# A change to a kernel

A Trainium2 kernel in raw Bass. Each change is traced through the code before it is run; then its result is given, and at the end why.

## The inputs

From the reference program:

~~~python
D_MODEL = 1024
BATCH = 1
SEQ = 1024
DEPTH = 1
DEC_BATCH = 8
DEC_SEQ = 1
PAST_LEN = 4096
PAGE_SIZE = 128
ATTN_WIDTH = D_MODEL // 2
POOL_WIDTH = D_MODEL - ATTN_WIDTH
N_HEADS = 8
HEAD_DIM = ATTN_WIDTH // N_HEADS
POOL_WINDOWS = (2, 4, 8, 16)
N_POOL_GROUPS = len(POOL_WINDOWS)
POOL_GROUP_DIM = POOL_WIDTH // N_POOL_GROUPS
POOL_STATE_LEN = max(POOL_WINDOWS) - 1
D_FF = -(-8 * D_MODEL // 768) * 256
IN_COLS = 3 * ATTN_WIDTH + N_HEADS + POOL_WIDTH
QBLOCK = 128
DEEPNORM_ALPHA = (2.0 * DEPTH) ** 0.25
DEEPNORM_BETA = (8.0 * DEPTH) ** -0.25
LN_EPS = 1e-5
NEG_INF = -1e30
kernel_name = "hymba_fox_poolformer_deepnorm_step"
~~~

The reference program's inputs, by name, type and shape:

~~~text
x_prompt: float32 [1, 1024, 1024]
x_sample: float32 [8, 1, 1024]
cache_k: float32 [1, 320, 128, 8, 64]
cache_v: float32 [1, 320, 128, 8, 64]
cache_logf: float32 [1, 320, 128, 8]
state_pool: float32 [1, 8, 15, 512]
page_table: int32 [8, 32]
w_in: float32 [1, 1024, 2056]
b_f: float32 [1, 8]
w_pool: float32 [1, 4, 128, 128]
pool_scale: float32 [1, 512]
w_o: float32 [1, 1024, 1024]
ln1_g: float32 [1, 1024]
ln1_b: float32 [1, 1024]
w_gate: float32 [1, 1024, 2816]
w_up: float32 [1, 1024, 2816]
w_down: float32 [1, 2816, 1024]
ln2_g: float32 [1, 1024]
ln2_b: float32 [1, 1024]
~~~

## The kernel

This version passes the check below. Parts that the changes do not touch are left out, as marked.

~~~python
from contextlib import ExitStack
import numpy as np
import concourse.bass as bass
from concourse import mybir
F32 = mybir.dt.float32
F32R = mybir.dt.float32r
I32 = mybir.dt.int32
U32 = mybir.dt.uint32
ALU = mybir.AluOpType
ACT = mybir.ActivationFunctionType
AX = mybir.AxisListType
P = 128
D = 1024
KC = D // P
ROWS = 1024
RT = ROWS // P
NB = 8
H = 8
HD = 64
AW = H * HD
PAIRS = H // 2
STEPS = 2 * RT
# ... lines 23 to 25 left out
CH = 4
NCH = NPAGE // CH
KP = 2
NKP = NPAGE // KP
KS = 3
KE = 4
NE = 2
EARLY = NE * NKP
POOL_PAGES = 320
DFF = 2816
FT = DFF // P
SCALE = HD ** -0.5
# ... lines 38 to 42 left out
WS = 3
# ... lines 44 to 49 left out
TILES = list(range(3 * PAIRS)) + [3 * PAIRS + g for g in reversed(range(GROUPS))]
CATORDER = (0, 1, 2, 7, 6, 5, 3, 4)
SLOTS = PAIRS * STEPS
def product_steps():
    share = [RT + 4 - s % RT for s in range(STEPS) for _ in range(2)]
    chunks, last = {}, {}
    for p in range(PAIRS):
        positions = range(3 * p + 3, 3 * p + 6) if p + 1 < PAIRS else range(3 * PAIRS, NWT)
        steps = [(n, m, k) for n in positions for m in range(3) for k in range(KC)]
        at = 0
        for c in range(2 * STEPS):
# ... lines 61 to 64 left out
            at = to
# ... lines 66 to 116 left out
def parts(kind, g):
# ... lines 118 to 145 left out
        self.eng, self.sem, self.n = eng, sem, 0
# ... lines 147 to 150 left out
def numbered(names):
    return {name: n for n, name in enumerate(names)}
def build(nc, t):
    ctx = ExitStack()
    with ctx:
        def sb(name, shape, dt=F32):
            return ctx.enter_context(nc.sbuf_tensor(name, shape, dt))
        def sem(name):
            return ctx.enter_context(nc.semaphore(name))
        XH = sb("XH", [P, KC, XW], F32R)
        XL = sb("XL", [P, KC, XW], F32R)
        WR = sb("WR", [P, WS, D])
        WH = sb("WH", [P, WS, D], F32R)
# ... lines 164 to 169 stand in the diff
        causalR = sb("causalR", [P, P], F32R)
        blkmask = sb("blkmask_sb", [P, H])
# ... lines 172 to 184 left out
        CS = sb("CS", [P, KC, NB])
        LNEW = sb("LNEW", [NB, NB, H])
# ... lines 187 to 193 stand in the diff
        dg = sb("dg", [H, H])
        rden = sb("rden", [P, 1])
# ... lines 196 to 205 left out
        PSM = ctx.enter_context(nc.psum_tensor("PSM", [P, 8, HALF], F32))
# ... lines 207 to 217 left out
        def output_weights(m):
# ... lines 219 to 221 left out
            else:
                part = (WH, WL) if m in (0, 3) else (R2, R2)
                at = 2 * (m in (1, 4))
# ... lines 225 to 238 left out
        TB = PSM[:, 4:6, :].rearrange("p a n -> p (a n)")
        OB = PSM[:, 6, :]
        B7 = PSM[:, 7, :]
        causal = GB[:].rearrange("p t h -> p (t h)")[:, 0:P]
        sc = SC[:].rearrange("p t h -> p (t h)")
        xs_raw, wf_raw = sc[:, 2 * KC * NB:3 * KC * NB], sc[:, 3 * KC * NB:]
# ... lines 245 to 256 stand in the diff
        fz, fa, fb, fnf = (AR[0:H, n * 1040:n * 1040 + FRW] for n in range(4))
# ... lines 258 to 264 stand in the diff
        EARLY_SCORES = [PR[:], PDN[:].rearrange("p a q n -> p (a q n)").rearrange("p (t h) -> p t h", h=H)]
        WIN_AT = (8 * D + 8, 9 * D + 16)
        SN = AR[0:NB, 2 * D:2 * D + NWT * P]
        UN = WR[0:STATE, 2, AW:D]
        PROD = WR[32:32 + NB, 2, AW:D]
        XR = AR[:, 4 * D:8 * D].rearrange("p (i n) -> p i n", i=HRT)
        WP = QB[:].rearrange("p (g n) -> p g n", g=GROUPS)
        STT = WR[0:NB * STATE, 2, 0:AW]
# ... lines 273 to 275 left out
        SS = gb[:, 96:128].rearrange("p (g n) -> p g n", g=GROUPS)
        SD = gb[:, 128:160].rearrange("p (g n) -> p g n", g=GROUPS)
# ... lines 278 to 283 stand in the diff
            return dst[:, m * TH:min((m + 1) * TH, ROWS)]
        KR = [AR[:, n * D:(n + 1) * D] for n in range(KS)]
        LATE_SCORES = AR[:, KS * D:(KS + 1) * D].rearrange("p (b t h) -> p b t h", b=4, t=NPAGE)
        def scores_of(b):
            return SC[:] if b < NE or b == NE + 4 else LATE_SCORES[:, (b - NE) % 5 % 4]
        VR = [AR[:, n * 2 * D:(n + 1) * 2 * D] for n in (2, 3)]
        LG, LB = AR[:, 8 * D:9 * D], AR[:, 9 * D:10 * D]
        GU = AR[:, 8 * D:9 * D]
        AM = AR[:, 9 * D:9 * D + AW]
        VS = AR[:, 9 * D + AW:10 * D]
# ... lines 294 to 296 left out
        xs1, xs2 = AR[0:NB, 6 * D:7 * D], AR[0:NB, 7 * D:8 * D]
        svec = AR[0:NB, 9 * D:10 * D]
# ... lines 299 to 302 left out
        def slots():
            return [(x, *divmod(x, STEPS)) for x in range(SLOTS + 2)]
        order, torder = ["F"], ["F", ("kn", 0)]
        for x, p, s in slots():
# ... lines 307 to 319 stand in the diff
        def raw_slot(e):
            return e % WS if e < KC + 2 * WS else 0
# ... lines 322 to 331 left out
        tb_full, tb_free = sem("tb_full"), sem("tb_free")
        ob_full, ob_free = sem("ob_full"), sem("ob_free")
        dve_chain, pool_chain = sem("dve_chain"), sem("pool_chain")
        f_z, f_t, f_u, f_l, f_done = (sem("f_" + n) for n in ("z", "t", "u", "l", "done"))
        negF_st, g_st, misc_st = sem("negF_st"), sem("g_st"), sem("misc_st")
        nf_ld = [sem("nf_ld0"), sem("nf_ld1")]
# ... lines 338 to 343 stand in the diff
        cat_hi, cat_lo = sem("cat_hi"), sem("cat_lo")
        wo_ld, wo_hi, wo_lo = sem("wo_ld"), sem("wo_hi"), sem("wo_lo")
# ... lines 346 to 353 left out
        ke_ld = [sem(f"ke_ld{n}") for n in range(KE)]
        qw_ld = [sem("qw_ld0"), sem("qw_ld1")]
        qw_used, q_st, sc_st, sc_ld = (sem(n) for n in ("qw_used", "q_st", "sc_st", "sc_ld"))
        v_ld = [sem("v_ld0"), sem("v_ld1")]
        k_mul, k_red, v_used, bank6_zero = sem("k_mul"), sem("k_red"), sem("v_used"), sem("bank6_zero")
# ... lines 359 to 364 left out
        e_ld, e_cs, e_gs, e_g1, e_sum, e_var, e_sd, e_rs, e_x1, e_t, e_xt, e_vec_ld = (
            sem("e_" + n) for n in ("ld", "cs", "gs", "g1", "sum", "var", "sd", "rs", "x1", "t", "xt", "vec_ld"))
# ... lines 367 to 369 left out
        def _(sp):
# ... lines 371 to 379 left out
            for dst, src in ((xs_raw, t["xsT"]), (wf_raw, t["wf"])):
                sp.dma_start(dst, src).then_inc(xswf_ld, 16)
            def entry(e):
# ... lines 383 to 385 left out
                if e == 1 or e > KC:
                    src = t["w_in"][TILES[0 if e == 1 else e - KC]]
                else:
                    src = t["xT"][:, max(0, e - 1), :]
                sp.dma_start(WR[:, raw_slot(e), :], src).then_inc(raw_ld[raw_slot(e)], 16)
            def row_bias(p, hh):
                sp.dma_start(NF[hh], negF_d[2 * p + hh:2 * p + hh + 1, :].to_broadcast([P, ROWS])).then_inc(nf_ld[hh], 16)
            for e in range(WS):
                entry(e)
            for dst, src in ((bfc[:], t["bf"]), (scanmask, t["scanmask"]), (cum, t["cum"]),
                             (ident[:], t["ident"]), (causal, t["causal"]), (psc[:], t["pscale"]),
                             (gumask[:], t["gumask"]), (page[:], t["page"]), (LNEW[:], t["newmask"]), (blkmask[:], t["blkmask"])):
                sp.dma_start(dst, src).then_inc(small_ld, 16)
            def query_weights(p):
                if p == 0:
                    sp.wait_ge(ent_lo, KC + WS + 1)
                elif p == 1:
                    sp.wait_ge(ent_lo, KC + 2 * WS)
                elif p == 2:
                    sp.wait_ge(qw_used, 1)
                else:
                    sp.wait_ge(ob_full, O["q", 0] + 1)
                sp.dma_start(KE_SLOTS[2 + p % 2], t["w_in"][3 * p]).then_inc(qw_ld[p % 2], 16)
            def early_keys(n):
                if n >= KE:
                    pages(n, KE_SLOTS, n % KE, t["cache_k"], ke_ld, k_red, n - KE + 1)
                else:
                    pages(n, KE_SLOTS, n, t["cache_k"], ke_ld)
            def early_scores(b):
                sp.wait_ge(k_red, NKP * (b + 1))
                sp.dma_start(SC_d[b].rearrange("p (t h) -> p t h", h=H), EARLY_SCORES[b % 2]).then_inc(sc_st, 16)
            def queries(b):
                if b >= 1:
                    sp.wait_ge(k_mul, NKP * b)
                sp.dma_start(QB[:], q_d[b:b + 1, :].to_broadcast([P, AW])).then_inc(qb_ld, 16)
# ... lines 421 to 423 left out
            for hh in range(2):
                row_bias(0, hh)
# ... lines 426 to 429 left out
            for dst, src in ((RC, t["rcnt"]), (SEL, t["sel"])):
                sp.dma_start(dst, src).then_inc(mix_ld, 16)
            query_weights(2)
            query_weights(3)
            for x, p, s in slots():
                if x == 6:
                    sp.wait_ge(tb_full, T["g", 1] + 1)
                    early_keys(0)
                    early_keys(1)
                    sp.wait_ge(ob_free, O["q", 1] + 1)
                    sp.dma_start(q_d, QB[0:NB, :]).then_inc(q_st, 16)
                    sp.wait_ge(qw_used, 2)
                    early_keys(2)
                    early_keys(3)
                    sp.wait_ge(q_st, 16)
                    queries(0)
                for n in range(2 * WS + 1, NWT):
                    if ENTRY[n - 1] + 2 == x:
                        entry(KC + n)
# ... lines 449 to 454 left out
                for n in range(KE, EARLY):
                    if ERED[n - KE] == x:
# ... lines 457 to 461 left out
                if x == ERED[-1] + 1:
                    early_scores(NE - 1)
                    sp.wait_ge(k_mul, EARLY)
                    sp.dma_start(WP, t["w_pool"]).then_inc(mix_ld, 16)
            def output_load_raw(m):
                if m >= 1:
                    sp.wait_ge(wo_lo, m)
                sp.dma_start(WR[:, 0:2, :].rearrange("p a n -> p (a n)"), t["w_o4"][OCHUNK[m]]).then_inc(wo_ld, 16)
# ... lines 470 to 474 left out
            def weight_tile(e):
# ... lines 476 to 478 left out
                sp.dma_start(WR[:, raw_weight(e), :], weight_source(kind, f)).then_inc(ffn_ld[raw_weight(e)], 16)
            sp.wait_ge(ent_lo, KC + NWT)
            sp.wait_ge(k_red, EARLY)
            output_load_raw(0)
            sp.dma_start(STT, t["state"]).then_inc(stt_ld, 16)
            output_load_raw(1)
# ... lines 485 to 492 stand in the diff
            sp.wait_ge(sn_st, 16 * 3)
            sp.wait_ge(ob_free, O["sw"] + 1)
            sp.wait_ge(tb_free, T["un"] + 1)
# ... lines 496 to 498 left out
            sp.wait_ge(g_st, 16 * NB)
# ... lines 500 to 503 left out
            sp.dma_start(LG, t["ln1_g"].to_broadcast([P, D])).then_inc(ln1_ld, 16)
            sp.dma_start(LB, t["ln1_b"].to_broadcast([P, D])).then_inc(ln1_ld, 16)
            sp.wait_ge(cat_lo, 2 * KC)
            for i in range(HRT, RT):
                sp.dma_start(ACC[:, i, :], t["x"][i * P:(i + 1) * P, :]).then_inc(x_ld, 16)
# ... lines 509 to 523 left out
            def stream_tile(n):
                if n < 2:
                    sp.wait_ge(k_red, NB * NKP)
# ... lines 527 to 598 left out
        def _(pool):
            link = Chain(pool, pool_chain)
# ... lines 601 to 655 left out
            for g in reversed(range(GROUPS)):
# ... lines 657 to 662 left out
                at = WIN_AT[0]
                link(pool.tensor_copy(AR[:, at:at + 1], u[:, 0:1]))
                ins = pool.tensor_tensor(AR[:, at + 1:at + ROWS], u[:, 1:], u[:, 0:ROWS - 1], ALU.add)
                for n in range(1, g + 1):
                    link(ins)
                    src, dst = WIN_AT[(n + 1) % 2], WIN_AT[n % 2]
# ... lines 669 to 675 left out
            for c, dst in ((1, t["k_s"]), (2, t["v_s"])):
                pool.dma_start(dst.rearrange("b (p n) -> b p n", p=PAIRS), qkv[:, c]).then_inc(sn_st, 16)
            pool.dma_start(t["p_s"][:, STATE - 1, :], SN[:, 3 * PAIRS * P:]).then_inc(sn_st, 16)
            def rest(e):
# ... lines 680 to 682 left out
                pool.tensor_tensor(lo, WR[:, raw_weight(e), :], hi.bitcast(F32), ALU.subtract).then_inc(ffn_lo, 1)
# ... lines 684 to 696 left out
            for i in range(RT - 1):
# ... lines 698 to 700 left out
                pool.tensor_tensor(ACC[:, i, :], ACC[:, i, :], LB2, ALU.add).then_inc(n2_b, 1)
        @block.scalar
        def _(act):
            def entry_hi(e):
                act.wait_ge(raw_ld[raw_slot(e)], raw_count(e))
                if e == 1 or e > KC:
# ... lines 707 to 709 left out
                    dst = WH[:, tile_slot(n), :]
                else:
                    dst = XH[:, max(0, e - 1), 0:ROWS]
                act.copy(dst, WR[:, raw_slot(e), :]).then_inc(ent_hi, 1)
            def keep(n, m):
# ... lines 715 to 717 left out
                elif 3 <= n < 3 * PAIRS:
                    kind, p = n % 3, n // 3
                    if kind == 0:
                        act.wait_ge(conv_lo, 6 * (p - 1) + 4)
                    elif kind == 2:
                        act.wait_ge(tb_full, T["vn", p - 1] + 1)
# ... lines 724 to 737 stand in the diff
                    act.copy(SST[:, TILES[n], :], third(n, m)[:, LASTW:])
                    act.copy(raw_product(n, m), third(n, m)[:, 0:LASTW]).then_inc(pt_free, 1)
            def query_hi(p, hh):
                a = slice(64 * hh, 64 * hh + 64)
                act.wait_ge(pt_free, 9 * p + 3)
                if p >= 1:
                    act.wait_ge(s_full, U["s", STEPS * (p - 1) + RT * hh + RT - 1] + 1)
                act.copy(R2[a, 3 * hh, :], QX[a, :]).then_inc(conv_hi, 1)
            def key_hi(p, hh, n):
                a, b = slice(64 * hh, 64 * hh + 64), slice(64 - 64 * hh, 128 - 64 * hh)
                act.wait_ge(pt_free, 9 * p + 6)
                if p >= 1:
# ... lines 750 to 757 stand in the diff
                act.wait_ge(tb_full, T["kn", p] + 1)
                if p >= 1:
# ... lines 760 to 772 stand in the diff
                    act.wait_ge(pt_full, 3 * (NWT - 1))
                elif m < 3:
                    act.wait_ge(pt_full, 3 * NWT)
                    act.wait_ge(s_full, U["s", SLOTS - 1] + 1)
                else:
                    act.wait_ge(o_full, OINDEX[(HRT - 1, 0) if m == 3 else (RT - 1, 1)] + 1)
                hi = (WH[:, 0:2, :], R2[:, 0:2, :], R2[:, 4:6, :], WH[:, 0:2, :], R2[:, 0:2, :])[m]
# ... lines 780 to 787 stand in the diff
                act.copy(XH[:, k, hc], ACC[:, k, hc]).then_inc(cat_hi, 1)
            act.wait_ge(xswf_ld, 32)
            act.copy(XH[:, :, ROWS:], xs_raw.rearrange("p (k n) -> p k n", k=KC)).then_inc(small_hi, 1)
            act.copy(wfH[:].rearrange("p k n -> p (k n)"), wf_raw).then_inc(small_hi, 1)
# ... lines 792 to 794 left out
            act.copy(identR[:], ident[:]).then_inc(cons_hi, 1)
            act.copy(causalR[:], causal).then_inc(cons_hi, 1)
# ... lines 797 to 816 left out
            for x, p, s in slots():
                if x < SLOTS:
                    w = (x % RT + 1) * P
                    act.wait_ge(s_free, U["s", x] + 1)
# ... lines 821 to 828 stand in the diff
                    key_rows(p + 1)
                if x < SLOTS:
                    for n, m, k in CHUNKS[p, 2 * s]:
# ... lines 832 to 843 stand in the diff
                            keep(n, m)
# ... lines 845 to 853 left out
                for n in range(2 * WS, NWT):
                    if ENTRY[n] == x:
# ... lines 856 to 865 stand in the diff
                cat_rows_hi(1, k)
            output_hi(2)
            def tile_hi(e):
# ... lines 869 to 874 left out
                elif kind == "U" and f >= 1:
# ... lines 876 to 880 left out
                act.copy(weight_slot(kind, f)[0], WR[:, raw_weight(e), :]).then_inc(ffn_hi, 1)
# ... lines 882 to 884 left out
            def rows_hi(v):
                act.wait_ge(tb_full, T["x1", v] + 1)
                act.copy(XH[:, :, v * P:(v + 1) * P], TB.rearrange("p (k n) -> p k n", k=KC)).then_inc(x1_hi, 1)
            def rows_alpha(v):
                act.wait_ge(x1_hi, v + 1)
                act.mul(ACC[:, v, :], ACC[:, v, :], ALPHA).then_inc(n1_alpha, 1)
# ... lines 891 to 907 left out
            def hidden_hi(f):
                act.wait_ge(gu_done, f + 1)
                act.copy(R2[:, 2 * (f % 2), :], GU).then_inc(hh_done, 1)
# ... lines 911 to 983 left out
        def _(pe):
# ... lines 985 to 988 left out
            def claim_tb(n):
                if n >= 1:
                    pe.wait_ge(tb_free, n)
                return TB
            def claim_ob(n):
                if n >= 1:
                    pe.wait_ge(ob_free, n)
                return OB
# ... lines 997 to 1012 left out
            def turn(src, n=RT):
                for i in range(n):
                    ins = pe.transpose(TB[:, i * P:(i + 1) * P], src(i), ident[:])
                return ins
# ... lines 1017 to 1019 left out
            for k in range(KC):
                pe.wait_ge(ent_lo, x_entered(k))
                for m in range(3):
# ... lines 1023 to 1025 left out
                    if k == KC - 1 and m >= 1:
                        ins.then_inc((s_full, tb_full)[m - 1], 1)
# ... lines 1028 to 1032 left out
            ob = claim_ob(O["ft"])
            for i in range(RT):
                pe.transpose(ob[:, i * H:(i + 1) * H], fz[:, i * P:(i + 1) * P], ident[0:H, 0:H])
            pe.transpose(ob[0:NB, RT * H:(RT + 1) * H], fz[:, ROWS:FRW], ident[0:H, 0:H]).then_inc(ob_full, 1)
# ... lines 1037 to 1039 left out
            turn(lambda i: KX[0][:, i * P:(i + 1) * P]).then_inc(tb_full, 1)
            pe.wait_ge(cons_hi, 2)
            def scores(x, p, s):
                hh, i = s // RT, s % RT
                if i == 0:
                    pe.wait_ge(conv_hi, 6 * p + 3 * hh + 3)
                    pe.wait_ge(conv_lo, 6 * p + 3 * hh + 3)
                ps, w = claim(U["s", x]), (i + 1) * P
                for c in range(0, w, HALF):
                    n = min(HALF, w - c)
                    diag = c + n == w
                    for part in (1, 2):
                        ins = pe.matmul(ps[:, c:c + n], R2[:, 3 * hh, i * P:(i + 1) * P],
                                        R2[:, 3 * hh + part, c:c + n], start=(part == 1),
                                        stop=(part == 2 and not diag))
                    if diag:
# ... lines 1056 to 1075 stand in the diff
                pe.wait_ge(mix_ld, 16 * 3)
                for half in range(2):
                    hc = slice(half * HALF, (half + 1) * HALF)
                    ins = pe.matmul(ps[:, hc], WP[:, g, :], AR[:, at + half * HALF:at + (half + 1) * HALF],
                                    start=True, stop=True)
                ins.then_inc(s_full, 1)
            def sample_queries(m):
                ob = claim_ob(O["q", m])
                for p in (2 * m, 2 * m + 1):
                    pe.wait_ge(qw_ld[p % 2], 16 * (p // 2 + 1))
                    for k in range(KC):
                        ins = pe.matmul(ob[0:NB, (p % 2) * P:(p % 2 + 1) * P], xs_raw[:, k * NB:(k + 1) * NB],
                                        KE_SLOTS[2 + p % 2][:, k * P:(k + 1) * P], start=(k == 0), stop=(k == KC - 1))
                    ins.then_inc(ob_full if p % 2 else qw_used, 1)
# ... lines 1090 to 1095 stand in the diff
                    pe.wait_ge(suf_scan, 2)
                    ob = claim_ob(O["c"])
                    for m in range(2):
                        ins = pe.matmul(ob[:, m * H:(m + 1) * H], cum, suftot[:, m, :], start=True, stop=True)
                    ins.then_inc(ob_full, 1)
                if x in (4, 5):
                    pe.wait_ge(ob_free, O["c"] + 1)
                    claim_tb(T["g", x - 4])
                    turn(lambda h: LS[:, x - 4, h * P:(h + 1) * P]).then_inc(tb_full, 1)
                if s == 1 and p < PAIRS:
# ... lines 1106 to 1113 stand in the diff
                    turn(lambda i: KX[(p + 1) % 2][:, i * P:(i + 1) * P]).then_inc(tb_full, 1)
                if x < SLOTS:
# ... lines 1116 to 1118 left out
                if 0 <= v < SLOTS:
                    claim_tb(T["t", v])
                    pe.wait_ge(e_done, v + 1)
                    turn(lambda i: L[v % 2][:, i * P:(i + 1) * P], n=v % RT + 1).then_inc(tb_full, 1)
                if x in MIXSLOT:
                    mixer(MIXSLOT[x])
# ... lines 1125 to 1139 stand in the diff
            pe.wait_ge(stt_ld, 16)
            for g in range(GROUPS):
                ins = pe.matmul(ob[:, g * NB:(g + 1) * NB], STT[:, g * P:(g + 1) * P], SEL[:, g, :], start=True, stop=True)
            ins.then_inc(ob_full, 1)
            claim_tb(T["un"])
            pe.wait_ge(u_tail, GROUPS)
            for g in range(GROUPS):
                ins = pe.transpose(TB[0:STATE, g * P:(g + 1) * P], UT[:, g, 0:STATE], ident[:])
            ins.then_inc(tb_full, 1)
            mixer(0)
            def sample_mixer():
                ob = claim_ob(O["sw"])
# ... lines 1152 to 1154 left out
                ins.then_inc(ob_full, 1)
            def rows_turn(v):
                claim_tb(T["x1", v])
                pe.wait_ge(n1_b, v + 1)
                turn(lambda k: ACC[:, v, k * P:(k + 1) * P]).then_inc(tb_full, 1)
            def maximum(b):
                pe.wait_ge(m_max, b + 1)
                pe.transpose(PSM[0:H, 6, 0:P], mxp[:], ident[:]).then_inc(m_t, 1)
# ... lines 1163 to 1352 left out
        def _(dve):
            link = Chain(dve, dve_chain)
# ... lines 1355 to 1387 left out
            def mixer_input(g):
                at = window(g)
# ... lines 1390 to 1413 left out
            def keep_sample(m):
                dve.wait_ge(tb_full, T["sn", m] + 1)
                dve.tensor_copy(SN[:, m * D:(m + 1) * D], TB[0:NB, :]).then_inc(tb_free, 1)
            dve.wait_ge(small_hi, 2)
            dve.tensor_tensor(XL[:, :, ROWS:], xs_raw.rearrange("p (k n) -> p k n", k=KC), XH[:, :, ROWS:].bitcast(F32),
                              ALU.subtract).then_inc(small_lo, 1)
            dve.tensor_tensor(wfL[:].rearrange("p k n -> p (k n)"), wf_raw,
                              wfH[:].rearrange("p k n -> p (k n)").bitcast(F32), ALU.subtract).then_inc(small_lo, 1)
# ... lines 1422 to 1426 left out
            dve.wait_ge(tb_full, T["F"] + 1)
            for m, bank in enumerate((0, 1, 4)):
                ins = dve.tensor_scalar(fz[:, m * TH:(m + 1) * TH], PSM[0:H, bank, 0:TH], bfc[:], None, ALU.add)
                ins.then_inc(tb_free if m == 2 else s_free if m == 1 else dve_chain, 1)
            link.n += 1
            dve.wait_ge(dve_chain, link.n)
            dve.wait_ge(s_free, 1)
            dve.wait_ge(tb_free, 1)
            dve.scalar_tensor_tensor(out=fa, in0=fz, scalar=-1.0, in1=fz, op0=ALU.mult, op1=ALU.max).then_inc(f_z, 1)
            dve.wait_ge(f_t, 1)
            dve.tensor_scalar(fnf, fb, 1.0, None, ALU.add).then_inc(f_u, 1)
# ... lines 1438 to 1443 left out
            dve.tensor_tensor(fz, fz, fa, ALU.subtract).then_inc(f_done, 1)
            dve.wait_ge(f_done, 1)
            link(dve.tensor_tensor_scan(fnf[:, 0:ROWS], fone, fz[:, 0:ROWS], 0.0, ALU.mult, ALU.subtract))
            dve.tensor_scalar(fnf[:, 0:ROWS], fnf[:, 0:ROWS], 1.0 / SCALE, None, ALU.mult).then_inc(f_done, 1)
            key_lo(0, 0, 0)
            key_lo(0, 0, 1)
            dve.wait_ge(ob_full, O["ft"] + 1)
            dve.wait_ge(small_lo, 2)
            link(dve.tensor_copy(f_rows.rearrange("p i h -> p (i h)"), OB[:, 0:RT * H]))
            dve.tensor_copy(f_new[:], OB[0:NB, RT * H:(RT + 1) * H]).then_inc(ob_free, 1)
            query_lo(0, 1)
            key_lo(0, 1, 0)
# ... lines 1456 to 1461 stand in the diff
                    w = (i + 1) * P
                    dve.wait_ge(s_full, U["s", x] + 1)
                    if i == 0:
                        dve.wait_ge(nf_ld[hh], 16 * (p + 1))
                    if x >= 2:
                        dve.wait_ge(tb_full, T["t", x - 2] + 1)
                    dve.tensor_tensor_reduce(L[x % 2][:, 0:w], S[:, 0:w], NF[hh][:, 0:w], -SCALE, 3e38,
                                             ALU.add, ALU.min, negm[:, x % 2:x % 2 + 1]).then_inc(s_free, 1)
# ... lines 1470 to 1473 left out
                if s == 0 and 1 <= p < PAIRS:
                    query_lo(p, 1)
# ... lines 1476 to 1481 stand in the diff
                if x in (3, 5):
                    m = (x - 3) // 2
                    dve.wait_ge(ob_full, O["q", m] + 1)
                    dve.tensor_copy(QB[0:NB, 2 * m * P:(2 * m + 2) * P], OB[0:NB, 0:2 * P]).then_inc(ob_free, 1)
                if x == 2:
                    dve.wait_ge(suf_scan, 2)
                    dve.wait_ge(ob_full, O["c"] + 1)
                    for m in range(2):
                        ls = LS[:, m, :].rearrange("p (h k) -> p h k", h=H)
                        tot = OB[:, m * H:(m + 1) * H].rearrange("p (h o) -> p h o", o=1).to_broadcast([P, H, P])
                        ins = dve.tensor_tensor(ls, tot, ls, ALU.subtract)
                    ins.then_inc(ob_free, 1)
                if x in (4, 5):
                    m = x - 4
                    dve.wait_ge(tb_full, T["g", m] + 1)
# ... lines 1497 to 1533 stand in the diff
                    dve.tensor_copy(suftot[:, x, :], LS[:, x, :].rearrange("p (h k) -> p h k", h=H)[:, :, P - 1]
                                    ).then_inc(suf_scan, 1)
                if x + 1 in MIXSLOT:
                    mixer_input(MIXSLOT[x + 1])
                if x == SLOTS - 2:
                    output_lo(0)
            def output(n):
# ... lines 1541 to 1543 left out
                dve.scalar_tensor_tensor(out=ACC[:, i, cols], in0=(XR if i < HRT else ACC)[:, i, cols], scalar=ALPHA,
                                         in1=output_bank(n), op0=ALU.mult, op1=ALU.add).then_inc(o_free, 1)
            def statistics(i, rows, src, done):
# ... lines 1547 to 1550 left out
                dve.tensor_scalar(sd[0:rows, i, 1:2], mv[0:rows, i, 1:2], EPS, None, ALU.add).then_inc(done, 1)
            def inverse(i, rows, done):
                link(dve.reciprocal(rs[0:rows, i, 0:1], sd[0:rows, i, 0:1]))
                dve.scalar_tensor_tensor(out=rs[0:rows, i, 1:2], in0=mv[0:rows, i, 0:1], scalar=-1.0,
                                         in1=rs[0:rows, i, 0:1], op0=ALU.mult, op1=ALU.mult).then_inc(done, 1)
            def half_statistics(i, half):
                return dve.bn_stats(st[:, half, :], ACC[:, i, half * HALF:(half + 1) * HALF])
            def row_scale(i):
                link(dve.bn_aggr(mv[:, i, :], st[:].rearrange("p a n -> p (a n)")))
                dve.tensor_scalar(sd[:, i, 1:2], mv[:, i, 1:2], EPS, None, ALU.add).then_inc(n1_var, 1)
# ... lines 1561 to 1564 left out
            def row_shift(i):
                dve.wait_ge(n1_sd, i + 1)
                dve.reciprocal(rs[:, i, 0:1], sd[:, i, 0:1]).then_inc(n1_rs, 1)
                dve.wait_ge(n1_rs, i + 1)
                dve.scalar_tensor_tensor(out=ACC[:, i, :], in0=ACC[:, i, :], scalar=rs[:, i, 0:1], in1=LB,
                                         op0=ALU.mult, op1=ALU.add).then_inc(n1_b, 1)
            def rows_lo(v):
                cols = slice(v * P, (v + 1) * P)
                dve.wait_ge(x1_hi, v + 1)
                dve.tensor_tensor(XL[:, :, cols], TB.rearrange("p (k n) -> p k n", k=KC),
                                  XH[:, :, cols].bitcast(F32), ALU.subtract).then_inc(tb_free, 1)
# ... lines 1576 to 1839 left out
def kernel(x_prompt, x_sample, cache_k, cache_v, cache_logf, state_pool, page_table, w_in, b_f, w_pool, pool_scale,
# ... lines 1841 to 1856 left out
    def sample_stream():
        out = np.zeros((len(STREAM), P, 2 * D), np.float32)
        for n, (kind, g, r) in enumerate(STREAM):
            if kind in "WD":
                m = arr["w_o" if kind == "W" else "w_down"][0]
                first = (2 * g if kind == "W" else 4 * g + 2 * r) * P
                rows = m[first:first + 2 * P]
# ... lines 1864 to 1881 left out
    scanmask = np.ones((P, H, P), np.float32)
# ... lines 1883 to 1891 left out
    ins = {
        "xT": chunked(x.T), "xsT": chunked(xs.T).reshape(P, -1), "x": x, "xs": xs,
        "w_in": tiles(pair_order, P), "wf": chunked(wf).reshape(P, -1), "bf": arr["b_f"].reshape(H, 1),
        "w_pool": arr["w_pool"][0].transpose(1, 0, 2), "pscale": arr["pool_scale"].reshape(GROUPS, P).T,
        "ws": sample_stream(), "w_o4": tiles(arr["w_o"][0], OCW),
        "ffn": np.stack([tiles(arr["w_gate"][0], P), tiles(arr["w_up"][0], P), arr["w_down"][0].reshape(FT, P, D)], axis=1),
# ... lines 1898 to 1922 left out
~~~

## The check

Each version is built for the chip and then run in the instruction-level simulator with its race detector on. The run must end, and the outputs must be finite and agree with the reference within bounds. A version can fail by a data race, a semaphore race, a deadlock, NaN or inf, wrong values, a read of memory that it has not written, or a refusal by the build. The simulator fills memory that was never written with NaN and refuses most reads of bytes that still belong to an earlier tile.

## Change 1, to the kernel above

~~~diff
--- before.py
+++ after.py
@@ -164,6 +164,8 @@
         WL = sb("WL", [P, WS, D], F32R)
         R2 = sb("R2", [P, 6, D], F32R)
         ACC = sb("ACC", [P, RT, D])
+        with nc.sbuf_tensor("SPLIT", [P, 8 * D], F32R) as SPLIT:
+            pass
         AR = sb("AR", [P, 10 * D + 16])
         ident = sb("ident_sb", [P, P])
         identR = sb("identR", [P, P], F32R)
@@ -187,7 +189,7 @@
         lsub = sb("lsub", [NB, H])
         negm = sb("negm", [P, 2])
         rsum = sb("rsum", [P, 2])
-        rinv = sb("rinv", [P, 2])
+        rinv = sb("rinv", [P, RT, 2])
         mxp = sb("mxp", [P, H])
         Mb = sb("Mb", [P, H])
         gm = sb("gm", [H, 1])
@@ -245,12 +247,12 @@
         f_rows = sc[:, 3 * KC * NB:].rearrange("p (i h) -> p i h", h=H)
         PD, PND = PDN[:, 0], PDN[:, 1]
         L = [AR[:, n * D:(n + 1) * D] for n in (0, 1)]
-        PT = [AR[:, n * D:(n + 1) * D] for n in (2, 3)]
+        PT = SPLIT[:, 2 * D:4 * D].rearrange("p (k a n) -> p k a n", k=RT, a=2)
         NF = [AR[:, n * D:(n + 1) * D] for n in (4, 5)]
-        AO = AR[:, 6 * D:7 * D]
+        VHL = SPLIT[:, 6 * D:8 * D].rearrange("p (k h a n) -> p k h a n", k=RT, h=2, a=2)
         VST = AR[:, 8 * D:9 * D]
         KN = AR[:, 9 * D:10 * D]
-        VN = [ACC[:, 5, :], AR[:, 7 * D:8 * D]]
+        VN = ACC[:, 5, :]
         QX = ACC[:, 6, :]
         KX = [ACC[:, 7, :], ACC[:, 4, :]]
         FRW = ROWS + NB
@@ -258,7 +260,7 @@
         fone = AR[0:H, 4160:4160 + ROWS]
         LF, LS = ACC[:, 0:2, :], ACC[:, 2:4, :]
         GT = ACC[:, 0:2, :]
-        scanmask = VN[1]
+        scanmask = ACC[:, 4, :]
         cum = PR[:].rearrange("p t h -> p (t h)")[:, 0:P]
         SST = sc[:, 0:NWT * NB].rearrange("p (j b) -> p j b", b=NB)
         KE_SLOTS = [ACC[:, 2, :], ACC[:, 3, :], WR[:, 2, :], WR[:, 1, :]]
@@ -278,6 +280,7 @@
         UT = gb[:, 160:224].rearrange("p (g n) -> p g n", g=GROUPS)
         def window(g):
             return WIN_AT[g % 2]
+        HOME = [ACC[:, 7, :], ACC[:, 1, :], ACC[:, 7, :], ACC[:, 3, :]]
         def raw_product(n, m):
             kind, p = n % 3, n // 3
             dst = ACC[:, TILES[n] - 3 * PAIRS + GROUPS, :] if n >= 3 * PAIRS else (QX, KX[p % 2], VST)[kind]
@@ -307,13 +310,12 @@
             order += [("s", x)] if x < SLOTS else []
             torder += [("g", x - 4)] if x in (4, 5) else []
             torder += [("vn", p)] if s == 1 and p < PAIRS else []
-            torder += [("ct", p - 1)] if s == 2 and p >= 1 else []
             torder += [("kn", p + 1)] if s == 11 and p + 1 < PAIRS else []
             torder += [("t", x - 1)] if 1 <= x <= SLOTS else []
             order += [("w", MIXSLOT[x])] if x in MIXSLOT else []
         U = numbered(order + [("w", 0)])
-        T = numbered(torder + [("ct", PAIRS - 1), ("sn", 0), ("sn", 1), "un"] + [("x1", i) for i in range(RT)])
-        O = numbered(["ft", "c", ("pv", 0), ("q", 0), ("pv", 1), ("pv", 2), ("q", 1)] + [("pv", x) for x in range(3, SLOTS)]
+        T = numbered(torder + [("sn", 0), ("sn", 1), "un"] + [("x1", i) for i in range(RT)])
+        O = numbered(["ft", ("pv", 0), "c", ("pv", 1), ("q", 0), ("pv", 2), ("pv", 3), ("q", 1)] + [("pv", x) for x in range(4, SLOTS)]
                     + ["sp", "sw"])
         def entered(n):
             return 2 if n == 0 else KC + n + 1
@@ -338,6 +340,7 @@
         idx_ld, logf_ld = sem("idx_ld"), sem("logf_ld")
         suf_scan, conv_hi, conv_lo = sem("suf_scan"), sem("conv_hi"), sem("conv_lo")
         kn_st, vn_st, e_done, inv_done = sem("kn_st"), sem("vn_st"), sem("e_done"), sem("inv_done")
+        pt_hi, vn_kept, home_done = sem("pt_hi"), sem("vn_kept"), sem("home_done")
         pads, u_win, u_tail, d_done = sem("pads"), sem("u_win"), sem("u_tail"), sem("d_done")
         mix_ld, stt_ld, sn_st = sem("mix_ld"), sem("stt_ld"), sem("sn_st")
         sd_done, lnew_done = sem("sd_done"), sem("lnew_done")
@@ -485,8 +488,7 @@
             sp.wait_ge(s_free, U["s", SLOTS - 1] + 1)
             for i in range(HRT):
                 if i == 2:
-                    sp.wait_ge(tb_full, T["ct", PAIRS - 1] + 1)
-                    sp.wait_ge(vn_st, 16 * PAIRS)
+                    sp.wait_ge(ob_full, O["pv", SLOTS - 1] + 1)
                 sp.dma_start(XR[:, i, :], t["x"][i * P:(i + 1) * P, :]).then_inc(xr_ld, 16)
             sp.wait_ge(ob_full, O["pv", SLOTS - 1] + 1)
             output_load_raw(2)
@@ -724,14 +726,17 @@
                     elif p >= 2:
                         act.wait_ge(conv_lo, 6 * (p - 2) + 6)
                         act.wait_ge(tb_full, T["kn", p - 2] + 1)
+                        if p == 2:
+                            act.wait_ge(home_done, 1)
                 elif n >= 3 * PAIRS:
                     g = TILES[n] - 3 * PAIRS
                     if g == 0:
                         act.wait_ge(tb_full, T["kn", PAIRS - 1] + 1)
                     act.wait_ge(conv_lo, 6 * (PAIRS - 1) + (6 if g == 0 else 4) if g in (0, 2) else 6 * (PAIRS - 1))
+                    if g == 3:
+                        act.wait_ge(home_done, 2)
                     if g == 1:
-                        act.wait_ge(ob_full, O["pv", SLOTS - STEPS - 1] + 1)
-                        act.wait_ge(vn_st, 16 * (PAIRS - 1))
+                        act.wait_ge(vn_st, 16 * PAIRS)
                 if m < 2:
                     act.copy(raw_product(n, m), third(n, m)).then_inc(pt_free, 1)
                 else:
@@ -750,8 +755,11 @@
                     act.wait_ge(s_full, U["s", STEPS * (p - 1) + RT * hh + RT - 1] + 1)
                 act.copy(R2[(a, b)[n], 3 * hh + 1, :], KX[p % 2][a, :]).then_inc(conv_hi, 1)
             def store_rows(kind, p):
-                act.wait_ge(tb_free, T[kind, p] + 1)
-                src, dst, stored = (KN, t["k_p"], kn_st) if kind == "kn" else (VN[p % 2], t["v_p"], vn_st)
+                if kind == "kn":
+                    act.wait_ge(tb_free, T["kn", p] + 1)
+                else:
+                    act.wait_ge(vn_kept, p + 1)
+                src, dst, stored = (KN, t["k_p"], kn_st) if kind == "kn" else (VN, t["v_p"], vn_st)
                 act.dma_start(dst[:, p * P:(p + 1) * P].rearrange("(i q) n -> q i n", q=P),
                               src.rearrange("q (i n) -> q i n", i=RT)).then_inc(stored, 16)
             def key_rows(p):
@@ -760,13 +768,20 @@
                     act.wait_ge(kn_st, 16 * p)
                 act.copy(KN, TB).then_inc(tb_free, 1)
                 store_rows("kn", p)
-            def keep_pair(p):
-                act.wait_ge(tb_full, T["ct", p] + 1)
+            def value_rows(p):
+                act.wait_ge(tb_full, T["vn", p] + 1)
+                if p >= 1:
+                    act.wait_ge(ob_full, O["pv", STEPS * p - 1] + 1)
+                    act.wait_ge(vn_st, 16 * p)
+                act.copy(VHL.rearrange("p k h a n -> p (k h) a n")[:, :, 0, :], TB.rearrange("p (k n) -> p k n", n=HD))
+                act.copy(VN, TB).then_inc(vn_kept, 1)
+            def keep_home(p):
+                act.wait_ge(ob_free, O["pv", STEPS * p + STEPS - 1] + 1)
                 if p == 0:
                     act.wait_ge(g_st, 16 * NB)
-                elif p == 2:
+                else:
                     act.wait_ge(k_red, EARLY)
-                act.copy(ACC[:, p, :], TB).then_inc(tb_free, 1)
+                act.copy(ACC[:, p, :], HOME[p]).then_inc(home_done, 1)
             def output_hi(m):
                 act.wait_ge(wo_ld, 16 * (m + 1))
                 if m == 0:
@@ -780,8 +795,10 @@
                 act.copy(hi, WR[:, 0:2, :]).then_inc(wo_hi, 1)
             def cat_rows_hi(half, k):
                 act.wait_ge(pt_full, 3 * NWT)
-                if k < PAIRS:
-                    act.wait_ge(tb_free, T["ct", k] + 1)
+                if k in (0, 2):
+                    act.wait_ge(home_done, k // 2 + 1)
+                elif k < PAIRS:
+                    act.wait_ge(ob_free, O["pv", STEPS * k + STEPS - 1] + 1)
                 else:
                     act.wait_ge(s_free, U["w", k - GROUPS] + 1)
                 hc = slice(half * HALF, (half + 1) * HALF)
@@ -821,8 +838,10 @@
                     act.activation(L[x % 2][:, 0:w], L[x % 2][:, 0:w], ACT.Exp, scale=-1.0,
                                    bias=negm[:, x % 2:x % 2 + 1], accum_out=rsum[:, x % 2:x % 2 + 1]
                                    ).then_inc(e_done, 1)
-                if s == 2 and p >= 1:
-                    keep_pair(p - 1)
+                if s == 1 and p < PAIRS:
+                    value_rows(p)
+                if s == 2 and p in (1, 3):
+                    keep_home(p - 1)
                 if s == 3 and p < PAIRS:
                     store_rows("vn", p)
                 if s == 11 and p + 1 < PAIRS:
@@ -832,12 +851,12 @@
                         if k == KC - 1:
                             keep(n, m)
                 v = x - 1
-                if 0 <= v < SLOTS and v % 2:
-                    w = (v % RT + 1) * P
+                if 0 <= v < SLOTS:
+                    n = v % RT + 1
                     act.wait_ge(tb_full, T["t", v] + 1)
-                    if v >= 2:
-                        act.wait_ge(ob_full, O["pv", v - 2] + 1)
-                    act.copy(PT[1][:, 0:w], TB[:, 0:w]).then_inc(tb_free, 1)
+                    if v >= 1:
+                        act.wait_ge(ob_full, O["pv", v - 1] + 1)
+                    act.copy(PT[:, 0:n, 0, :], TB[:, 0:n * P].rearrange("p (k n) -> p k n", n=P)).then_inc(pt_hi, 1)
                 if x < SLOTS:
                     for n, m, k in CHUNKS[p, 2 * s + 1]:
                         if k == KC - 1:
@@ -856,10 +875,7 @@
                         entry_hi(KC + n)
                 if x == SLOTS - 3:
                     output_hi(0)
-            for k in CATORDER[:3]:
-                cat_rows_hi(0, k)
-            keep_pair(PAIRS - 1)
-            for k in CATORDER[3:]:
+            for k in CATORDER:
                 cat_rows_hi(0, k)
             output_hi(1)
             for k in CATORDER:
@@ -1056,20 +1072,17 @@
                         ins = pe.matmul(ps[:, w - P:w], identR[:], causalR[:], start=False, stop=True)
                 ins.then_inc(s_full, 1)
             def weighted_values(v):
-                p, s = divmod(v, STEPS)
-                hh, i = s // RT, s % RT
-                ob = claim_ob(O["pv", v])
+                p, at = divmod(v, STEPS)
+                hh, i = at // RT, at % RT
+                claim_ob(O["pv", v])
+                pe.wait_ge(inv_done, v + 1)
+                pe.transpose(OB[0:HD, 2 * P:3 * P], rinv[:, i, hh:hh + 1].to_broadcast([P, HD]), ident[:])
                 pe.wait_ge(tb_free, T["t", v] + 1)
                 pe.wait_ge(tb_free, T["vn", p] + 1)
                 for kt in range(i + 1):
-                    ins = pe.matmul(ob[:, 0:HD], PT[v % 2][:, kt * P:(kt + 1) * P],
-                                    VN[p % 2][:, kt * P + hh * HD:kt * P + hh * HD + HD],
-                                    start=(kt == 0), stop=(kt == i))
+                    ins = pe.matmul(OB[:, 0:2 * P], VHL[:, kt, hh].rearrange("p a n -> p (a n)"),
+                                    PT[:, kt].rearrange("p a n -> p (a n)"), start=(kt == 0), stop=(kt == i))
                 ins.then_inc(ob_full, 1)
-            def turn_pair(p):
-                claim_tb(T["ct", p])
-                pe.wait_ge(ob_free, O["pv", STEPS * p + STEPS - 1] + 1)
-                turn(lambda i: AO[:, i * P:(i + 1) * P]).then_inc(tb_full, 1)
             def mixer(g):
                 pe.wait_ge(d_done, GROUPS - g)
                 ps, at = claim(U["w", g]), window(g)
@@ -1090,6 +1103,8 @@
             for x, p, s in slots():
                 if x < SLOTS:
                     scores(x, p, s)
+                if x >= 2:
+                    weighted_values(x - 2)
                 if x in (3, 5):
                     sample_queries((x - 3) // 2)
                 if x == 2:
@@ -1106,8 +1121,6 @@
                     claim_tb(T["vn", p])
                     pe.wait_ge(pt_free, 9 * p + 9)
                     turn(lambda i: VST[:, i * P:(i + 1) * P]).then_inc(tb_full, 1)
-                if s == 2 and p >= 1:
-                    turn_pair(p - 1)
                 if s == 11 and p + 1 < PAIRS:
                     claim_tb(T["kn", p + 1])
                     pe.wait_ge(pt_free, 9 * p + 15)
@@ -1125,15 +1138,12 @@
                 if x < SLOTS:
                     for n, m, k in CHUNKS[p, 2 * s + 1]:
                         product_step(n, m, k)
-                if x >= 2:
-                    weighted_values(x - 2)
             def turn_sample(m):
                 pe.wait_ge(pt_free, 3 * NWT)
                 claim_tb(T["sn", m])
                 for j in range(8):
                     ins = pe.transpose(TB[0:NB, j * P:(j + 1) * P], SST[:, 8 * m + j, :], ident[:])
                 ins.then_inc(tb_full, 1)
-            turn_pair(PAIRS - 1)
             turn_sample(0)
             turn_sample(1)
             ob = claim_ob(O["sp"])
@@ -1456,6 +1466,22 @@
             key_lo(0, 1, 1)
             for n in range(WS):
                 entry_lo(KC + WS + n)
+            def output_rows(v):
+                q, r = divmod(v, STEPS)
+                hh, i = r // RT, r % RT
+                rows, dims = slice(i * P, (i + 1) * P), slice(64 * hh, 64 * hh + HD)
+                dve.wait_ge(ob_full, O["pv", v] + 1)
+                if q in (0, 2) and r == 0:
+                    dve.wait_ge(conv_lo, 6 * q + 6)
+                    dve.wait_ge(tb_free, T["kn", q] + 1)
+                elif q == 1 and r == 0:
+                    dve.wait_ge(g_st, 16 * NB)
+                elif r == 0:
+                    dve.wait_ge(k_red, EARLY)
+                out = HOME[q][dims, rows]
+                link(dve.tensor_reduce(out, OB[0:HD, 0:2 * P].rearrange("p (a n) -> p n a", a=2), AX.X, ALU.add))
+                link(dve.tensor_tensor(out, out, OB[HD:P, 0:P], ALU.add))
+                dve.tensor_tensor(out, out, OB[0:HD, 2 * P:3 * P], ALU.mult).then_inc(ob_free, 1)
             for x, p, s in slots():
                 if x < SLOTS:
                     hh, i = s // RT, s % RT
@@ -1476,6 +1502,8 @@
                 if s == 1 and 1 <= p < PAIRS:
                     key_lo(p, 1, 0)
                     key_lo(p, 1, 1)
+                if x >= 2:
+                    output_rows(x - 2)
                 for n in range(EARLY):
                     if ERED[n] == x and EMUL.index(EMUL[n]) == n:
                         reduce_keys(n)
@@ -1497,37 +1525,24 @@
                     dve.tensor_copy(GT[:, m, :].rearrange("p (r h) -> p r h", h=H),
                                     TB.rearrange("p (h r) -> p r h", h=H)).then_inc(tb_free, 1)
                 if s == 1 and p < PAIRS:
-                    dve.wait_ge(tb_full, T["vn", p] + 1)
-                    if p >= 2:
-                        dve.wait_ge(vn_st, 16 * (p - 1))
-                    dve.tensor_copy(VN[p % 2], TB).then_inc(tb_free, 1)
+                    dve.wait_ge(vn_kept, p + 1)
+                    parts = VHL.rearrange("p k h a n -> p (k h) a n")
+                    dve.tensor_tensor(parts[:, :, 1, :], TB.rearrange("p (k n) -> p k n", n=HD),
+                                      parts[:, :, 0, :].bitcast(F32), ALU.subtract).then_inc(tb_free, 1)
                 v = x - 1
                 if 0 <= v < SLOTS:
-                    if v % 2 == 0:
-                        w = (v % RT + 1) * P
-                        dve.wait_ge(tb_full, T["t", v] + 1)
-                        if v >= 2:
-                            dve.wait_ge(ob_full, O["pv", v - 2] + 1)
-                        dve.tensor_copy(PT[0][:, 0:w], TB[:, 0:w]).then_inc(tb_free, 1)
+                    q, r = divmod(v, STEPS)
+                    hh, i = r // RT, r % RT
+                    dve.wait_ge(pt_hi, v + 1)
+                    dve.tensor_tensor(PT[:, 0:i + 1, 1, :], TB[:, 0:(i + 1) * P].rearrange("p (k n) -> p k n", n=P),
+                                      PT[:, 0:i + 1, 0, :].bitcast(F32), ALU.subtract).then_inc(tb_free, 1)
                     dve.wait_ge(e_done, v + 1)
-                    if v >= 2:
-                        dve.wait_ge(ob_free, O["pv", v - 2] + 1)
-                    dve.reciprocal(rinv[:, v % 2:v % 2 + 1], rsum[:, v % 2:v % 2 + 1]).then_inc(inv_done, 1)
+                    dve.reciprocal(rinv[:, i, hh:hh + 1], rsum[:, v % 2:v % 2 + 1]).then_inc(inv_done, 1)
                 for n in range(EARLY):
                     if ERED[n] == x and EMUL.index(EMUL[n]) != n:
                         reduce_keys(n)
                 if x in MIXSLOT:
                     mixer_output(MIXSLOT[x])
-                v = x - 2
-                if v >= 0:
-                    q, r = divmod(v, STEPS)
-                    hh, i = r // RT, r % RT
-                    dve.wait_ge(ob_full, O["pv", v] + 1)
-                    dve.wait_ge(inv_done, v + 1)
-                    if r == 0 and q >= 1:
-                        dve.wait_ge(tb_full, T["ct", q - 1] + 1)
-                    dve.tensor_scalar(AO[:, i * P + hh * HD:i * P + hh * HD + HD], OB[:, 0:HD],
-                                      rinv[:, v % 2:v % 2 + 1], None, ALU.mult).then_inc(ob_free, 1)
                 if x < 2:
                     dve.wait_ge(logf_ld, 32)
                     link(dve.tensor_tensor_scan(LS[:, x, :], scanmask, LF[:, x, :], 0.0, ALU.mult, ALU.add))
~~~

### Trace

Step 1, the diff in order.
- `SPLIT` is an F32R tensor of 8·D columns, released at once; `AR` follows it.
- `rinv` grows to [P, RT, 2].
- `PT` and `VHL` lie in `SPLIT` at 2D:4D and 6D:8D; `AO` goes; `VN` is ACC 5 only; `scanmask` is ACC 4.
- `HOME` is ACC 7, 1, 7, 3.
- The "ct" turns leave `T`; "c", "q" and "pv" are reordered in `O`.
- New semaphores: `pt_hi`, `vn_kept`, `home_done`.
- SP: the `XR` load from i == 2 waits for the last `pv`.
- ACT: `keep` gains `home_done` waits; `value_rows` and `keep_home` are new; `cat_rows_hi` waits change; the hi copy of `PT` runs every slot.
- PE: `weighted_values` moves after `scores`, transposes the broadcast `rinv` into bank 6 columns 256:384, and yields a [128, 256] product.
- DVE: `output_rows` is new; the lo halves of `PT` and `VHL` are subtracted; the old scaling goes.

Step 2, space and aliasing. The new persistent growth is `rinv`, from 8 to 64 bytes a partition. `SPLIT` needs 32768 bytes and `AR` 41024, so the reuse lies inside `AR` if both begin at the same address; the allocator's placement is not printed. PT at 2D:4D takes the old PT columns; VHL at 6D:8D takes the old `AO` and `VN[1]`. NF at 4D:6D stays clear.

Step 3, bank 6 order. `O` gives ft 0, pv0 1, c 2, pv1 3, q0 4, pv2 5, pv3 6, q1 7. PE at x = 2 runs pv0 then c; x = 3 pv1 then q0; x = 4 pv2; x = 5 pv3 then q1. DVE at x = 2 runs `output_rows(0)` then c, at x = 3 pv1 then q0, at x = 5 pv3 then q1. The two agree.

Step 4, the product. Does the matmul's start harm the transposed `rinv`? The Trainium skill's PSUM page says the first flag clears bits over the bank, not data, so columns 256:384 keep their values. Rows 0:64 hold the high values and 64:128 the low ones. `tensor_reduce` adds the two column halves, and `OB[HD:P, 0:P]` adds the low-value term against the high probabilities. Each DVE instruction has at most one PSUM input, and `link` orders the three.

Step 5, PT handoff. ACT's hi copy for v waits `ob_full` of pv v-1; PE waits `tb_free` of ("t", v), raised by DVE after it waits `pt_hi`. For v = 0, 1 and 63 the order is ACT, DVE, PE. `rinv[:, i, hh]` is rewritten 16 slots later, long after the transpose that `ob_full` pv v covers on PE.

Step 6, value rows. At x = 17 ACT waits `ob_full` pv 15; PE issues `weighted_values(15)` at x = 17 before the vn turn. `wait_ge(vn_st, 16 * p)` is met by the store at x = 3. No cycle there.

Step 7, `scanmask` in ACC 4, which is KX[1]. Its first overwrite is `keep(4, 0)`. ACT gets there near x = 6 and has by then waited `s_free` of slot 6, which DVE raises after the scans of x = 0 and 1. The earlier reads are done.

Step 8, HOME[0] = KX[0] = ACC 7. At x = 2 DVE waits `conv_lo` 6 and `tb_free` of ("kn", 0), both from before the loop. ACT runs `keep_home(0)` at x = 18 (p = 1, s = 2), raising `home_done` to 1. Position 7 (keys of pair 2) overwrites ACC 7 after `home_done >= 1`. When does that come? Pair 1 has 3 tiles × 3 thirds × 8 = 72 steps, and position 7's first third ends at index 31. Shares are 12, 12, 11, 11, ... 5, 5 twice over, 272 in all; 32/72 of 272 is 121, reached at s = 6, x = 22. That is four slots after the increment.

Step 9, the second use: HOME[2] = ACC 7. `keep` has `if g == 3: act.wait_ge(home_done, 2)`. The only increments are in `keep_home`, called by `if s == 2 and p in (1, 3): keep_home(p - 1)`. The value 2 arrives at p = 3, s = 2, which is x = 50.

`TILES` ends with reversed groups, so position 12 is g = 3. It is first in `range(3 * PAIRS, NWT)` for p = 3. With four groups there are 4·3·8 = 96 steps, and `keep(12, 0)` follows index 7. By shares, chunk 0 ends near 12/272·96 = 4.2 and chunk 1 near 24/272·96 = 8.5. So index 7 falls in chunk 1, s = 0, x = 48.

Step 10, is the split certain, given that lines 61 to 64 are left out? The printed consumers give a check: PE at s = 11 waits `pt_free` 9p + 15, which needs 48 of 72 steps; the proportional rule reaches 48 at the end of s = 9 (182/272·72 = 48.2). An even split would put 3 steps in each chunk and index 7 in chunk 2, s = 1, x = 49, still too early. Only a table that leaves fewer than 8 of 96 steps for four chunks would escape, against the large early shares.

Step 11, can another engine supply the increment? No: `home_done` is raised by `act.copy(ACC[:, p, :], HOME[p]).then_inc(home_done, 1)`, on the same ACT queue, and the call stands in slot 50, behind the wait in slot 48. Could `keep_home(2)` have run sooner? It needs `ob_free` of pv 47, and DVE runs `output_rows(47)` at x = 49. ACT halts at x = 48 with `home_done` = 1. The exp of x = 49 is never issued, so PE stops at its `e_done` wait and DVE follows.

Step 12, remaining places. In `keep`, g = 1 waits `vn_st` 64; the last store is at x = 51, while position 14's first third ends at 56/96 of 272 = 159, s = 8, later than 51. HOME[3] at x = 50 waits `k_red` EARLY; the `ERED` table is left out. `cat_rows_hi` waits for `home_done` 1 and 2 after the loop, which is never reached.

Step 13, weighing. The arithmetic, the bank 6 order and the PT handoffs hold as printed. The self-wait on `home_done` at x = 48 depends on no timing, only on the chunk table, which the printed shares and the s = 11 turn fix closely. The forecast is a hang: ACT waits for an increment that stands behind it on its own queue.

Verdict before the run: it deadlocks (chance of passing: 7 in 100).

### Result

The version deadlocked.

~~~text
DeadlockException: Deadlock detected!
simulate(): machine quiescent with 14 timeline(s) still parked — deadlock:
  Core 0: ACT waits for an instruction of its own.
  Core 0: ACT is stuck at I-8868 (TensorCopy, kernel.py:741): home_done (Sem144) is 1 and must be >= 2. ACT I-8893 (TensorCopy, kernel.py:784) would add 1, but comes 15 instructions after this wait, on the same engine.
  Core 0: DVE is stuck at I-18358 (TensorTensor, kernel.py:1381): conv_hi (Sem136) is 22 and must be >= 23. ACT I-8871 (TensorCopy, kernel.py:756) would add 1, but comes 2 instructions af
~~~

## Trying a fix

Steps 9 to 11 found this: ACT's wait for `home_done` 2, stuck at 1, precedes its own increment. DVE's missing `conv_hi` 23 follows that stall; its line is cut. Columns 0:2*TH of `HOME[2]` need vacating at slot 48; `KN` likely stands free then.

~~~diff
--- before.py
+++ after.py
@@ -282,4 +282,5 @@
             return WIN_AT[g % 2]
         HOME = [ACC[:, 7, :], ACC[:, 1, :], ACC[:, 7, :], ACC[:, 3, :]]
+        HOLD = AR[:, 9 * D + 16:9 * D + 16 + 2 * TH]
         def raw_product(n, m):
             kind, p = n % 3, n // 3
@@ -741,4 +742,6 @@
                     act.copy(raw_product(n, m), third(n, m)).then_inc(pt_free, 1)
                 else:
+                    if n == 3 * PAIRS:
+                        act.wait_ge(home_done, 3)
                     act.copy(SST[:, TILES[n], :], third(n, m)[:, LASTW:])
                     act.copy(raw_product(n, m), third(n, m)[:, 0:LASTW]).then_inc(pt_free, 1)
@@ -776,4 +779,8 @@
                 act.copy(VHL.rearrange("p k h a n -> p (k h) a n")[:, :, 0, :], TB.rearrange("p (k n) -> p k n", n=HD))
                 act.copy(VN, TB).then_inc(vn_kept, 1)
+            def hold_home():
+                act.wait_ge(ob_free, O["pv", 2 * STEPS + RT + 5] + 1)
+                act.wait_ge(kn_st, 16 * PAIRS)
+                act.copy(HOLD, HOME[2][:, 0:2 * TH]).then_inc(home_done, 1)
             def keep_home(p):
                 act.wait_ge(ob_free, O["pv", STEPS * p + STEPS - 1] + 1)
@@ -782,5 +789,10 @@
                 else:
                     act.wait_ge(k_red, EARLY)
-                act.copy(ACC[:, p, :], HOME[p]).then_inc(home_done, 1)
+                if p == 0:
+                    act.copy(ACC[:, p, :], HOME[p]).then_inc(home_done, 1)
+                else:
+                    act.wait_ge(home_done, 2)
+                    act.copy(ACC[:, p, 0:2 * TH], HOLD)
+                    act.copy(ACC[:, p, 2 * TH:], HOME[p][:, 2 * TH:]).then_inc(home_done, 1)
             def output_hi(m):
                 act.wait_ge(wo_ld, 16 * (m + 1))
@@ -797,5 +809,5 @@
                 act.wait_ge(pt_full, 3 * NWT)
                 if k in (0, 2):
-                    act.wait_ge(home_done, k // 2 + 1)
+                    act.wait_ge(home_done, k + 1)
                 elif k < PAIRS:
                     act.wait_ge(ob_free, O["pv", STEPS * k + STEPS - 1] + 1)
@@ -839,4 +851,6 @@
                                    bias=negm[:, x % 2:x % 2 + 1], accum_out=rsum[:, x % 2:x % 2 + 1]
                                    ).then_inc(e_done, 1)
+                if x == 3 * STEPS:
+                    hold_home()
                 if s == 1 and p < PAIRS:
                     value_rows(p)
~~~

At slot 48, pv 45 is already scaled, so ACT can save the first two thirds before `keep(12, 0)`. The last third should come at slot 51, after `keep_home(2)` raises `home_done` to 3. No space is added. The risks are left-out Pool writes in the saved columns, the unprinted `ERED` table behind the `k_red` waits, and later faults of the change that the hang hid. A pass is somewhat more likely than not. Chance of passing: 62 in 100.

The patched version passed the check.

The pass confirms that saving two thirds of `HOME[2]` first ends the hang in the simulator; the version was not run on a chip. It cures the fault and keeps the change, for two extra ACT copies (three in place of one for `HOME[2]`) and borrowed `KN` columns. "Columns 0:2*TH of `HOME[2]` need vacating at slot 48" is too wide: by the shares `keep(12, 1)` falls in slot 49. That `KN` stands free was guessed at left-out Pool lines.

## Why change 1 failed

A wait ahead of its only remaining increment on one in-order queue never ends; the rule comes from the code and the message. Before the change ACC 7 was no home: pair results gathered in `AO` and reached `ACC[:, p, :]` by `keep_pair`, so the g = 3 tile needed no such wait. The Trainium skill's PSUM page calls ScalarE's queue strict FIFO, so a chip would hang too (not run).

The trace in hindsight. The cause was reached; steps 9 to 11 decided it.

Step 11 is false in its tail: "so PE stops at its `e_done` wait and DVE follows". The message shows DVE waiting for `conv_hi` 23, held by ACT directly. By the code PE gets no further than x = 49, where the ("t", 48) turn needs `tb_free` of ("vn", 3), which needs ACT's `vn_kept`; the exp of x = 48 is already issued.

The numbers 272, 121, 182 and 159 recount correctly. Step 10 leaned on left-out chunk lines; the failing run settles that the wait precedes the increment. The `ERED` doubt in step 12 was open after that run. The patched version still has the `k_red` waits of `HOME[3]` and `keep_home(2)` at x = 50, and its pass shows that they are met.

To carry over. When a change adds a semaphore wait, such as one that guards the next writer of a reused buffer, place the wait and the increments that it needs in program order; if one in-order engine issues both, those increments must come first.
